# A change to a kernel

A Trainium2 kernel in Tile. Each change is traced through the code before it is run; then its result is given, and at the end why.

## The inputs

From the reference program:

~~~python
D_MODEL = 1024
BATCH = 1
SEQ = 256
DEPTH = 2
HEAD_DIM = 64
RWKV_HEADS = 8
RWKV_DIM = RWKV_HEADS * HEAD_DIM
DECAY_LORA = 64
ICLR_LORA = 64
GATE_LORA = 128
GA_Q_HEADS = 8
GA_KV_HEADS = 2
WA_Q_HEADS = 8
WA_KV_HEADS = 2
WINDOW = 128
BLOCK = 128
GRID_W = 64
ROPE_THETA = 10000.0
D_FF = 2816
N_BRANCH = 3
NORM_EPS = 1e-6
LNX_EPS = HEAD_DIM * 1e-5
NEG_INF = -1e30
RWKV_SPLITS = (RWKV_DIM, RWKV_DIM, RWKV_DIM, DECAY_LORA, DECAY_LORA, ICLR_LORA, ICLR_LORA, GATE_LORA)
RWKV_COLS = 3 * RWKV_DIM + 2 * DECAY_LORA + 2 * ICLR_LORA + GATE_LORA
GA_COLS = (GA_Q_HEADS + 2 * GA_KV_HEADS) * HEAD_DIM
WA_COLS = (WA_Q_HEADS + 2 * WA_KV_HEADS) * HEAD_DIM
GATE_COLS = N_BRANCH * D_MODEL
IN_COLS = RWKV_COLS + GA_COLS + WA_COLS + GATE_COLS
kernel_name = 'hybrid_rwkv7_axial_gqa_swa_macaron'
~~~

The reference program's inputs, by name, type and shape:

~~~text
x: float32 [1, 256, 1024]
ffn1_norm: float32 [2, 1024]
ffn1_w_up: float32 [2, 1024, 5632]
ffn1_w_down: float32 [2, 2816, 1024]
mix_norm: float32 [2, 1024]
w_in: float32 [2, 1024, 6528]
rwkv_mu: float32 [2, 1920]
rwkv_w0: float32 [2, 2, 512]
rwkv_w2: float32 [2, 2, 64, 512]
rwkv_a0: float32 [2, 2, 512]
rwkv_a2: float32 [2, 2, 64, 512]
rwkv_g2: float32 [2, 128, 512]
rwkv_k_k: float32 [2, 512]
rwkv_k_a: float32 [2, 512]
rwkv_r_k: float32 [2, 8, 64]
rwkv_lnx_g: float32 [2, 512]
rwkv_lnx_b: float32 [2, 512]
ga_q_norm: float32 [2, 64]
ga_k_norm: float32 [2, 64]
wa_sink: float32 [2, 8]
w_o_rwkv: float32 [2, 512, 1024]
w_o_ga: float32 [2, 512, 1024]
w_o_wa: float32 [2, 512, 1024]
w_out: float32 [2, 1024, 1024]
ffn2_norm: float32 [2, 1024]
ffn2_w_up: float32 [2, 1024, 5632]
ffn2_w_down: float32 [2, 2816, 1024]
final_norm: float32 [1024]
~~~

## The kernel

This version passes the check below. Parts that the changes do not touch are left out, as marked.

~~~python
from contextlib import ExitStack
import numpy as np
import concourse.bass as bass
import concourse.tile as tile
from concourse import mybir
F32 = mybir.dt.float32
F32R = mybir.dt.float32r
AF = mybir.ActivationFunctionType
ALU = mybir.AluOpType
AX = mybir.AxisListType
PSUM = bass.MemoryType.PSUM
D = 1024
S = 256
DFF = 2816
EPS = 1e-6
NRAW, NHI, NLO = 4, 4, 4
class Net:
    def __init__(self, ctx, tc, a, out):
        self.tc, self.nc, self.a, self.out = tc, tc.nc, a, out
        nc = tc.nc
        self.base = ctx.enter_context(tc.tile_pool(name="base", bufs=1))
        self.wp = ctx.enter_context(tc.tile_pool(name="wp", bufs=1))
        self.ps = ctx.enter_context(tc.tile_pool(name="ps", bufs=4, space=PSUM))
        b = self.base
        self.x = b.tile([128, 2, D], F32, name="x_res")
        self.hT = [b.tile([128, 8, S], F32R, name=f"hT{i}") for i in range(2)]
        self.ident = b.tile([128, 128], F32, name="ident")
        self.mhalf = b.tile([128, 16], F32, name="mhalf")
        nc.gpsimd.memset(self.mhalf, -0.5)
        self.first = True
    def load_x(self):
        nc, a = self.nc, self.a
        for t in range(2):
            for j in range(2):
                nc.sync.dma_start(out=self.x[:, t, 512 * j:512 * j + 512],
                                  in_=a["x"][0, 128 * t:128 * t + 128, 512 * j:512 * j + 512])
        nc.sync.dma_start(out=self.ident, in_=a["c_ident"])
    def unit(self, *srcs, lo_engine=None):
        nc = self.nc
        raw = self.wp.tile([128, 1024], F32, name="w_raw", tag="w_raw", bufs=NRAW)
# ... lines 41 to 51 left out
        hi = self.wp.tile([128, 1024], F32R, name="w_hi", tag="w_hi", bufs=NHI)
        lo = self.wp.tile([128, 1024], F32R, name="w_lo", tag="w_lo", bufs=NLO)
# ... lines 54 to 56 left out
    def mm3(self, out, xT, k, ts, wu, ws, start, stop):
        mm = self.nc.tensor.matmul
        xh, xl = xT[0][:, k, ts], xT[1][:, k, ts]
        wh, wl = wu[0][:, ws], wu[1][:, ws]
        mm(out, xh, wh, start=start, stop=False)
        mm(out, xh, wl, start=False, stop=False)
        mm(out, xl, wh, start=False, stop=stop)
    def acc(self, shape, name):
        return self.ps.tile(shape, F32, name=name, tag="acc", bufs=4)
    def bank(self, shape, name):
        return self.ps.tile(shape, F32, name=name, tag="aux", bufs=4)
    def split_T(self, src, n, dst, k0, ts, scale=1.0):
        nc = self.nc
        for j in range(0, n, 4):
            m = min(4, n - j)
            p = self.bank([128, 512], "tp")
            for i in range(m):
                nc.tensor.transpose(p[:, 128 * i:128 * i + 128], src[:, 128 * (j + i):128 * (j + i) + 128], self.ident)
            pv = p[:, :128 * m].rearrange("p (k t) -> p k t", k=m)
            self.split(pv, dst[0][:, k0 + j:k0 + j + m, ts], dst[1][:, k0 + j:k0 + j + m, ts], scale)
    def split(self, pv, hi, lo, scale=1.0):
        nc = self.nc
        nc.scalar.activation(hi, pv, AF.Copy, scale=scale)
        if scale == 1.0:
            nc.vector.tensor_tensor(lo, pv, hi.bitcast(F32), ALU.subtract)
        else:
            nc.vector.scalar_tensor_tensor(lo, pv, scale, hi.bitcast(F32), ALU.mult, ALU.subtract)
    def gain(self, src, alloc):
        t = alloc()
        self.nc.sync.dma_start(out=t[:, 0:D], in_=src.unsqueeze(0).to_broadcast([128, D]))
        return t
    def normed(self, t, g):
        nc = self.nc
        h = g[:, D * (t + 1):D * (t + 2)]
        ss = self.wp.tile([128, 1], F32, name="ss", tag="ss", bufs=2)
        rs = self.wp.tile([128, 1], F32, name="rs", tag="rs", bufs=2)
        nc.scalar.activation(h, self.x[:, t, :], AF.Square, accum_out=ss)
        nc.gpsimd.tensor_scalar(ss, ss, 1.0 / D, EPS, ALU.mult, ALU.add)
        nc.gpsimd.tensor_tensor(rs, ss, self.mhalf[:, 0:1], ALU.pow)
        nc.vector.scalar_tensor_tensor(h, self.x[:, t, :], rs, g[:, 0:D], ALU.mult, ALU.mult)
        return h
    def norm_T(self, t, g):
        self.split_T(self.normed(t, g), 8, self.hT, 0, slice(128 * t, 128 * t + 128))
    def store(self, t, g):
        self.nc.sync.dma_start(out=self.out[0, 128 * t:128 * t + 128, :], in_=self.normed(t, g))
    def follow(self, nxt, alloc):
        g = self.gain(nxt, alloc)
        last = len(nxt.shape) == 1 and nxt is self.a["final_norm"]
        return (lambda t: self.store(t, g)) if last else (lambda t: self.norm_T(t, g))
    def down(self, yT, w, nk, scale, then, tail=4):
        nc = self.nc
        acc = [[self.acc([128, 512], f"dn{t}{h}") for h in range(2)] for t in range(2)]
        held = []
# ... lines 110 to 124 left out
    def ffn(self, l, which, nxt, head=None):
        nc, a, tc = self.nc, self.a, self.tc
        wu, wd = a[f"{which}_w_up"][l], a[f"{which}_w_down"][l]
        with tc.tile_pool(name="ffn", bufs=1) as fp:
            sgv = [[fp.tile([128, 512], F32, name=f"{n}{i}") for i in range(3)] for n in ("sg", "av")]
            aT = [fp.tile([128, 22, S], F32R, name=f"aT{i}") for i in range(2)]
            alloc = lambda: fp.tile([128, 3 * D], F32, name="gh")
# ... lines 132 to 135 left out
            for g in range(6):
                ng = 512 if g < 5 else 256
                def one(kind, first):
                    res = [self.acc([128, 512], f"up{kind}{t}") for t in range(2)]
                    units = []
# ... lines 141 to 165 left out
                for t in range(2):
                    sg, av = sgv[0][(2 * g + t) % 3], sgv[1][(2 * g + t) % 3]
                    nc.scalar.activation(sg[:, :ng], gate[t][:, gs], AF.Silu)
                    nc.vector.tensor_tensor(av[:, :ng], sg[:, :ng], up[t][:, us], ALU.mult)
                    self.split_T(av, ng // 128, aT, 4 * g, slice(128 * t, 128 * t + 128))
            self.down(aT, wd, 22, 0.5, self.follow(nxt, alloc))
KAP = float(np.exp(-0.5))
R_MU, R_W0, R_A0, R_KK, R_KA, R_RK, R_LG, R_LB, R_N = 0, 15, 23, 31, 35, 39, 43, 47, 51
PARTS = [("rwkv_mu", 15), ("rwkv_w0", 8), ("rwkv_a0", 8), ("rwkv_k_k", 4), ("rwkv_k_a", 4), ("rwkv_r_k", 4), ("rwkv_lnx_g", 4), ("rwkv_lnx_b", 4)]
QKV0, GATE0 = 1920, 3456
def load_consts(n):
    nc, a, b = n.nc, n.a, n.base
    n.mask = b.tile([128, 128], F32, name="mask")
    n.eye2 = b.tile([128, 64], F32, name="eye2")
    n.bones = b.tile([128, 128], F32, name="bones")
    n.hsel = b.tile([128, 2], F32, name="hsel")
    n.scanm = b.tile([128, 520], F32, name="scanm")
    for t, nm in ((n.mask, "c_mask"), (n.eye2, "c_eye2"), (n.bones, "c_bones"), (n.hsel, "c_hsel"), (n.scanm, "c_scan")):
        nc.scalar.dma_start(out=t, in_=a[nm])
class Mixer:
    def __init__(self, n, l, mp):
        self.n, self.l, self.mp, self.nc, self.a = n, l, mp, n.nc, n.a
    def t(self, shape, name, tag=None, bufs=1, dt=F32):
        return self.mp.tile(shape, dt, name=name, tag=tag or name, bufs=bufs)
    def params(self):
        nc, l, a, n = self.nc, self.l, self.a, self.n
        rows = self.t([R_N, 128], "prow", tag="LR")
        r = 0
        for nm, k in PARTS:
            src = a[nm][l]
            if len(src.shape) == 2:
                src = src.rearrange("h c -> (h c)")
            nc.scalar.dma_start(out=rows[r:r + k, :], in_=src.rearrange("(n p) -> n p", p=128))
            r += k
        pp = n.bank([128, 512], "parp")
        nc.tensor.transpose(pp[:, :R_N], rows, n.ident[:R_N, :R_N])
        par = self.t([128, R_N], "par")
        nc.vector.tensor_copy(par, pp[:, :R_N])
        self.par = par
        self.c1 = self.t([128, 15], "c1")
        self.c2 = self.t([128, 15], "c2")
        self.wa0h = self.t([128, 16], "wa0h")
        self.kah = self.t([128, 4], "kah")
        self.ka1 = self.t([128, 4], "ka1m")
        v = nc.gpsimd.tensor_scalar
        v(self.c1, par[:, 0:15], -1.0, 1.0, ALU.mult, ALU.add)
        v(self.c2, par[:, 0:15], 0.5, None, ALU.mult)
        v(self.wa0h, par[:, 15:31], 0.5, None, ALU.mult)
        v(self.kah, par[:, R_KA:R_KA + 4], 0.5, None, ALU.mult)
        v(self.ka1, par[:, R_KA:R_KA + 4], -0.5, 1.0, ALU.mult, ALU.add)
        self.w2 = self.t([128, 512], "w2")
        self.a2 = self.t([128, 512], "a2")
        self.g2 = self.t([128, 512], "g2")
        nc.scalar.dma_start(out=self.w2, in_=a["rwkv_w2"][l].rearrange("d j c -> (d j) c"))
        nc.scalar.dma_start(out=self.a2, in_=a["rwkv_a2"][l].rearrange("d j c -> (d j) c"))
        nc.scalar.dma_start(out=self.g2, in_=a["rwkv_g2"][l])
    def proj(self, c0, first=False, lo=None):
        n, w = self.n, self.a["w_in"][self.l]
        res = [n.acc([128, 512], f"pj{t}") for t in range(2)]
        units = []
        for kp in range(4):
            u = n.unit(w[256 * kp:256 * kp + 256, c0:c0 + 512].rearrange("(k p) c -> p k c", p=128), lo_engine=lo)
            units.append(u)
            if not first:
                for kk in range(2):
                    for t in range(2):
                        k = 2 * kp + kk
                        n.mm3(res[t], n.hT, k, slice(128 * t, 128 * t + 128), u, slice(512 * kk, 512 * kk + 512), k == 0, k == 7)
        if first:
            for t in range(2):
                for k in range(8):
                    n.mm3(res[t], n.hT, k, slice(128 * t, 128 * t + 128), units[k // 2], slice(512 * (k % 2), 512 * (k % 2) + 512), k == 0, k == 7)
        return res
    def qkv(self):
        nc = self.nc
        att = self.t([128, 16 * 256], "att", tag="Z")
        self.qk = att[:, 0:3072].rearrange("p (t c) -> p t c", t=2)
        self.kT = att[:, 3072:3584].rearrange("p (k s) -> p k s", k=2)
        self.rope = att[:, 3584:4096].rearrange("p (i t c) -> p i t c", i=4, t=2)
        nc.scalar.dma_start(out=self.rope, in_=self.a["c_rope"].rearrange("i p t c -> p i t c"))
        at2 = self.t([128, 16 * 256], "at2", tag="LR")
        self.t2 = at2[:, 0:640]
        self.qT = at2[:, 640:1664].rearrange("p (k s) -> p k s", k=4)
        self.P = [at2[:, 1664 + 512 * i:2176 + 512 * i].rearrange("p (t s) -> p t s", t=2) for i in range(2)]
        self.PT = [at2[:, 2688 + 512 * i:3200 + 512 * i].rearrange("p (t s) -> p t s", t=2) for i in range(2)]
        self.wam = at2[:, 3712:3968]
        self.sm = at2[:, 3968:4096]
        at3 = self.t([128, 8 * 256], "at3", tag="LA")
        self.cg = at3[:, 0:512].rearrange("p (i t c) -> p i t c", i=4, t=2)
        self.gq = at3[:, 512:640].rearrange("p (i c) -> p i c", i=2)
        self.sink = at3[:, 640:648]
        self.t1 = at3[:, 704:1344]
        nc.scalar.dma_start(out=self.wam, in_=self.a["c_wam"])
        nc.scalar.dma_start(out=self.gq[:, 0, :], in_=self.a["ga_q_norm"][self.l].unsqueeze(0).to_broadcast([128, 64]))
        nc.scalar.dma_start(out=self.gq[:, 1, :], in_=self.a["ga_k_norm"][self.l].unsqueeze(0).to_broadcast([128, 64]))
        nc.scalar.dma_start(out=self.sink, in_=self.a["wa_sink"][self.l].unsqueeze(0).to_broadcast([128, 8]))
        for i in range(2):
            g = self.gq[:, i, :]
            nc.gpsimd.tensor_tensor(self.cg[:, 2 * i], self.rope[:, 0], g.unsqueeze(1).to_broadcast([128, 2, 64]), ALU.mult)
            gs = g.rearrange("p (r h f) -> p r h f", r=2, h=2)
            for t in range(2):
                so = self.cg[:, 2 * i + 1, t].rearrange("p (r h f) -> p r h f", r=2, h=2)
                si = self.rope[:, 1, t].rearrange("p (r h f) -> p r h f", r=2, h=2)
                for h in range(2):
                    nc.gpsimd.tensor_tensor(so[:, :, h], si[:, :, h], gs[:, :, 1 - h], ALU.mult)
        for i in range(3):
            r = self.proj(QKV0 + 512 * i, first=(i == 0))
            for t in range(2):
                nc.scalar.activation(self.qk[:, t, 512 * i:512 * i + 512], r[t], AF.Copy)
    def attention(self, kind):
        nc, n = self.nc, self.n
        V = nc.vector
        o = 768 * kind
        qk = self.qk
        if kind == 0:
            ss = self.sm[:, 0:20].rearrange("p (t h) -> p t h", t=2)
            rs = self.sm[:, 20:40].rearrange("p (t h) -> p t h", t=2)
            for t in range(2):
                nc.scalar.activation(self.t1, qk[:, t, 0:640], AF.Square)
                V.tensor_reduce(ss[:, t], self.t1.rearrange("p (h c) -> p h c", c=64), AX.X, ALU.add)
            nc.gpsimd.tensor_scalar(self.sm[:, 0:20], self.sm[:, 0:20], 1.0 / 64, EPS, ALU.mult, ALU.add)
            nc.gpsimd.tensor_tensor(self.sm[:, 20:40], self.sm[:, 0:20], n.mhalf[:, 0:1].to_broadcast([128, 20]), ALU.pow)
        for t in range(2):
            x = qk[:, t, o:o + 640]
            xh = x.rearrange("p (h c) -> p h c", c=64)
            t2h = self.t2.rearrange("p (h c) -> p h c", c=64)
            if kind == 0:
                secs = [(0, 8, self.cg[:, 0, t], self.cg[:, 1, t]), (8, 10, self.cg[:, 2, t], self.cg[:, 3, t])]
                nr, f = 2, 16
            else:
                secs = [(0, 10, self.rope[:, 2, t], self.rope[:, 3, t])]
                nr, f = 1, 32
            for h0, h1, C, Sn in secs:
                m = h1 - h0
                for r in range(nr):
                    for h in range(2):
                        dst = slice(32 * r + f * h, 32 * r + f * h + f)
                        src = slice(32 * r + f * (1 - h), 32 * r + f * (1 - h) + f)
                        V.tensor_tensor(t2h[:, h0:h1, dst], xh[:, h0:h1, src], Sn[:, dst].unsqueeze(1).to_broadcast([128, m, f]), ALU.mult)
                nc.gpsimd.tensor_tensor(xh[:, h0:h1, :], xh[:, h0:h1, :], C.unsqueeze(1).to_broadcast([128, m, 64]), ALU.mult)
            V.tensor_tensor(x, x, self.t2, ALU.add)
            if kind == 0:
                V.tensor_tensor(xh, xh, rs[:, t].unsqueeze(2).to_broadcast([128, 10, 64]), ALU.mult)
        for t in range(2):
            ts = slice(128 * t, 128 * t + 128)
            p = n.bank([128, 512], "qTp")
            for j in range(4):
# ... lines 313 to 315 left out
            nc.tensor.transpose(p[:, :128], qk[:, t, o + 512:o + 640], n.ident)
            nc.scalar.activation(self.kT[0:64, 0, ts], p[0:64, :128], AF.Copy)
            nc.scalar.activation(self.kT[64:128, 0, ts], p[0:64, :128], AF.Copy)
            V.tensor_copy(self.kT[0:64, 1, ts], p[64:128, :128])
            V.tensor_copy(self.kT[64:128, 1, ts], p[64:128, :128])
        yT = [self.t([128, 4, S], f"yT{i}", tag=f"yT{i}", bufs=2, dt=F32R) for i in range(2)]
        sm = self.sm
        yps = {}
        def soft(h):
            pr, e, kv = h // 2, h % 2, h // 4
            ep = slice(64 * e, 64 * e + 64)
            sc = n.bank([128, 2, 256], "sc")
            for t in range(2):
                nc.tensor.matmul(sc[:, t, :], self.qT[ep, pr, 128 * t:128 * t + 128], self.kT[ep, kv, :], start=True, stop=True)
            if kind == 1:
                mid = sc.rearrange("p t s -> p (t s)")[:, 128:384]
                V.tensor_tensor(mid, mid, self.wam, ALU.add)
            c = 40 + 8 * (h % 4)
            mx, nm, den = sm[:, c:c + 2], sm[:, c + 2:c + 4], sm[:, c + 4:c + 6]
            V.tensor_reduce(mx, sc, AX.X, ALU.max)
            if kind == 1:
                V.scalar_tensor_tensor(nm, mx, 0.125, self.sink[:, h:h + 1].to_broadcast([128, 2]), ALU.mult, ALU.max)
                V.tensor_scalar(nm, nm, -1.0, None, ALU.mult)
            else:
                V.tensor_scalar(nm, mx, -0.125, None, ALU.mult)
            P = self.P[h % 2]
            for t in range(2):
                nc.scalar.activation(P[:, t, :], sc[:, t, :], AF.Exp, scale=0.125, bias=nm[:, t:t + 1], accum_out=den[:, t:t + 1])
            if kind == 1:
                es = sm[:, c + 6:c + 8]
                nc.scalar.activation(es, nm, AF.Exp, bias=self.sink[:, h:h + 1])
                V.tensor_tensor(den, den, es, ALU.add)
            V.reciprocal(den, den)
            for t in range(2):
                V.tensor_scalar(P[:, t, :], P[:, t, :], den[:, t:t + 1], None, ALU.mult)
        def pv(h):
            pr, e, kv = h // 2, h % 2, h // 4
            ep = slice(64 * e, 64 * e + 64)
            P = self.P[h % 2]
            pt = n.bank([128, 2, 256], "ptp")
            for t in range(2):
                for kt in range(2):
                    nc.tensor.transpose(pt[:, kt, 128 * t:128 * t + 128], P[:, t, 128 * kt:128 * kt + 128], n.ident)
            PT = self.PT[h % 2]
            nc.scalar.activation(PT, pt, AF.Copy)
            if e == 0:
                yps[pr] = n.bank([128, 512], "yp")
            yp = yps[pr]
            for kt in range(2):
                nc.tensor.matmul(yp[ep, :256], qk[:, kt, o + 640 + 64 * kv:o + 704 + 64 * kv], PT[:, kt, :], start=(kt == 0), stop=(kt == 1))
            if e == 1:
                n.split(yp[:, :256], yT[0][:, pr, :], yT[1][:, pr, :])
        soft(0)
        for h in range(8):
            if h < 7:
                soft(h + 1)
            pv(h)
        return yT
    def rwkv_proj(self):
        nc, n, w = self.nc, self.n, self.a["w_in"][self.l]
        self.RKV = self.t([128, 3, 4, S], "RKV")
        self.LG = self.t([128, 3, S], "LG")
        scr = self.t([128, 520], "projpad", tag="kd")
        pad = [scr[:, 260 * i:260 * i + 258] for i in range(2)]
        scr2 = self.t([128, 512], "projsum", tag="kas", bufs=2)
        shts = [scr2[:, 256 * i:256 * i + 256] for i in range(2)]
        for p in pad:
            nc.gpsimd.memset(p[:, 0:1], 0.0)
            nc.gpsimd.memset(p[:, 257:258], 0.0)
        i = 0
        for g in (3, 1, 0, 2):
            if g == 0:
                self.lora_act()
                self.kk_norm()
            nch = 3 if g == 3 else 4
            wd = 128 * nch
            acc = [n.acc([128, 512], f"rk{j}") for j in range(nch)]
            units = []
            for kp in range(4):
                u = n.unit(w[256 * kp:256 * kp + 256, 512 * g:512 * g + wd].rearrange("(k p) c -> p k c", p=128))
                units.append(u)
            for kp in range(4):
                for j in range(nch):
                    for kk in range(2):
                        k = 2 * kp + kk
                        wh, wl = (x[:, wd * kk + 128 * j:wd * kk + 128 * j + 128] for x in units[kp])
                        mm = nc.tensor.matmul
                        o = acc[j][:, :S]
                        mm(o, wh, n.hT[0][:, k, :], start=(k == 0), stop=False)
                        mm(o, wh, n.hT[1][:, k, :], start=False, stop=False)
                        mm(o, wl, n.hT[0][:, k, :], start=False, stop=(k == 7))
            for j in range(nch):
                ch = 4 * g + j
                dst = self.LG[:, j, :] if g == 3 else self.RKV[:, g, j, :]
                p = pad[i % 2]
                i += 1
                nc.scalar.activation(p[:, 1:257], acc[j][:, :S], AF.Copy)
                nc.scalar.activation(dst, acc[j][:, :S], AF.Copy, scale=self.c1[:, ch:ch + 1])
                tt = shts[i % 2]
                nc.gpsimd.tensor_tensor(tt, p[:, 0:256], p[:, 2:258], ALU.add)
                nc.vector.scalar_tensor_tensor(dst, tt, self.c2[:, ch:ch + 1], dst, ALU.mult, ALU.add)
    def lora_act(self):
        nc = self.nc
        nc.scalar.activation(self.LG[:, 0, :], self.LG[:, 0, :], AF.Tanh)
        nc.scalar.activation(self.LG[:, 2, :], self.LG[:, 2, :], AF.Tanh, scale=0.5)
        nc.vector.tensor_scalar(self.LG[:, 2, :], self.LG[:, 2, :], 0.5, 0.5, ALU.mult, ALU.add)
    def head_rsqrt(self, sq, npair, mul, add, floor, nm):
        nc, n = self.nc, self.n
        sp = n.bank([128, 512], "hs")
        W = 2 * npair
        for t in range(2):
            for p in range(npair):
                nc.tensor.matmul(sp[:, W * t + 2 * p:W * t + 2 * p + 2], sq[:, p, 128 * t:128 * t + 128], n.hsel, start=True, stop=True)
        ss = self.t([128, 16], "hss", bufs=2)
        nc.vector.tensor_scalar(ss[:, :2 * W], sp[:, :2 * W], mul, add, ALU.mult, ALU.max if floor else ALU.add)
        nc.gpsimd.tensor_tensor(ss[:, :2 * W], ss[:, :2 * W], n.mhalf[:, :2 * W], ALU.pow)
        rb = nm.rearrange("p (h c) -> p h c", c=64)
        nc.scalar.activation(rb, ss[:, :2 * W].unsqueeze(2).to_broadcast([128, 2 * W, 64]), AF.Copy)
        banks = []
        for p0 in range(0, npair, 2):
# ... lines 436 to 439 left out
            banks.append(b)
        return banks
    def kk_norm(self):
        nc = self.nc
        self.kkh = self.t([128, 4, S], "kkh")
        scr = self.t([128, 2048], "kkscr", tag="bk8")
        sq = scr[:, 0:1024].rearrange("p (a s) -> p a s", a=4)
        for p in range(4):
            nc.scalar.activation(self.kkh[:, p, :], self.RKV[:, 1, p, :], AF.Copy, scale=self.par[:, R_KK + p:R_KK + p + 1])
        nc.scalar.activation(sq, self.kkh, AF.Square)
        banks = self.head_rsqrt(sq, 4, 1.0, 1e-24, True, scr[:, 1024:2048])
        for i in range(2):
            v = self.kkh[:, 2 * i:2 * i + 2, :]
            nc.vector.scalar_tensor_tensor(v, banks[i], 0.5, v, ALU.mult, ALU.mult)
    def prep(self, hf):
        nc, n = self.nc, self.n
        V = nc.vector
        ps = slice(2 * hf, 2 * hf + 2)
        r, k, v = (self.RKV[:, i, ps, :] for i in range(3))
        kk = self.kkh[:, ps, :]
        self.BK = self.t([128, 16, 2, 64], "BK", tag="bk8")
        self.ARV = self.t([128, 16, 3, 64], "ARV")
        self.kas = self.t([128, 2, S], "kas", bufs=2)
        self.Wc = self.t([128, 2, 2, 4], "Wc", bufs=2)
        for d in range(2):
            def R(x):
                return (x if d == 0 else x[:, :, ::-1]).rearrange("p a (c t) -> p a c t", c=4)
            ds = slice(64 * d, 64 * d + 64)
            wp, ap = n.bank([128, 2, S], "lw"), n.bank([128, 2, S], "la")
            sw = self.t([128, 2, 4, 65], "sw")
            th = self.t([128, 2, S], "tha")
            nc.gpsimd.memset(sw[:, :, :, 0:1], 0.0)
            for pp in range(2):
                p = 2 * hf + pp
                cs = slice(128 * p, 128 * p + 128)
                nc.tensor.matmul(wp[:, pp, :], self.w2[ds, cs], self.LG[ds, 0, :], start=True, stop=True)
                nc.tensor.matmul(ap[:, pp, :], self.a2[ds, cs], self.LG[ds, 1, :], start=True, stop=True)
                rv = (lambda x: x) if d == 0 else (lambda x: x[:, ::-1])
                nc.scalar.activation(sw[:, pp, :, 1:65], rv(wp[:, pp, :]).rearrange("p (c t) -> p c t", c=4), AF.Tanh, scale=0.5, bias=self.wa0h[:, 4 * d + p:4 * d + p + 1])
                nc.scalar.activation(th[:, pp, :], rv(ap[:, pp, :]), AF.Tanh, scale=0.5, bias=self.wa0h[:, 8 + 4 * d + p:8 + 4 * d + p + 1])
            V.tensor_scalar(sw[:, :, :, 1:65], sw[:, :, :, 1:65], 1.0, None, ALU.add)
            flat = sw.rearrange("p a c t -> p (a c t)")
            cs = flat
            V.tensor_tensor_scan(cs, n.scanm, flat, 0.0, ALU.mult, ALU.add)
            E1 = self.t([128, 2, 4, 65], "E1")
            Wi = self.t([128, 2, 4, 64], "Wi")
            nc.scalar.activation(E1.rearrange("p a c t -> p (a c t)"), cs, AF.Exp, scale=-0.5 * KAP)
            nc.scalar.activation(Wi, cs.rearrange("p (a c t) -> p a c t", a=2, c=4)[:, :, :, 1:65], AF.Exp, scale=0.5 * KAP)
            nc.gpsimd.tensor_copy(self.Wc[:, d], E1[:, :, :, 64])
            gs = slice(8 * d, 8 * d + 8)
            g4 = lambda x: x.rearrange("p (a c) t -> p a c t", a=2)
            V.tensor_tensor(g4(self.ARV[:, gs, 0, :]), R(r), E1[:, :, :, 1:65], ALU.mult)
            for e in range(2):
                eh = slice(64 * e, 64 * e + 64)
                V.scalar_tensor_tensor(g4(self.ARV[eh, gs, 1 + e, :]), R(kk)[eh], -2.0, E1[eh, :, :, 0:64], ALU.mult, ALU.mult)
                nc.scalar.activation(g4(self.ARV[eh, gs, 2 - e, :]), R(v)[eh], AF.Copy)
            kd = self.t([128, 2, S], "kd")
            for pp in range(2):
                p = 2 * hf + pp
                V.tensor_scalar(kd[:, pp, :], th[:, pp, :], self.kah[:, p:p + 1], self.ka1[:, p:p + 1], ALU.mult, ALU.add)
            if d == 0:
                nc.gpsimd.tensor_copy(self.kas, kd)
            else:
                nc.gpsimd.tensor_tensor(self.kas, self.kas, kd[:, :, ::-1], ALU.add)
            kd4 = kd.rearrange("p a (c t) -> p a c t", c=4)
            th4 = th.rearrange("p a (c t) -> p a c t", c=4)
            V.tensor_tensor(kd4, R(k), kd4, ALU.mult)
            V.scalar_tensor_tensor(th4, th4, 1.0, Wi, ALU.add, ALU.mult)
            for e in range(2):
                eh = slice(64 * e, 64 * e + 64)
                V.tensor_tensor(g4(self.BK[eh, gs, e, :]), R(kk)[eh], th4[eh], ALU.mult)
                nc.gpsimd.tensor_tensor(g4(self.BK[eh, gs, 1 - e, :]), kd4[eh], Wi[eh], ALU.mult)
    def wkv(self, hf):
        nc, n = self.nc, self.n
        V, mm = nc.vector, nc.tensor.matmul
        BK, ARV = self.BK, self.ARV
        LA = self.t([128, 2, 16, 64], "LAt", tag="LA")
        LR = self.t([128, 2, 16, 128], "LRt", tag="LR")
        Z = self.t([128, 2, 16, 128], "Zt", tag="Z")
        E = [slice(0, 64), slice(64, 128)]
        for q in range(4):
            for e in range(2):
                b = n.bank([128, 4, 128], "Lp")
                for c in range(4):
                    g = 4 * q + c
                    mm(b[:, c, :], BK[E[e], g].rearrange("p a t -> p (a t)"), ARV[E[e], g, 0:2 + e:1 + e, :], start=True, stop=True)
                gs = slice(4 * q, 4 * q + 4)
                V.tensor_tensor(LA[:, e, gs, :], b[:, :, 64:128], n.mask[:, 64:128].unsqueeze(1).to_broadcast([128, 4, 64]), ALU.mult)
                V.tensor_tensor(LR[:, e, gs, 0:64], b[:, :, 0:64], n.mask[:, 0:64].unsqueeze(1).to_broadcast([128, 4, 64]), ALU.mult)
        for e in range(2):
            for i in range(2):
                gs = slice(8 * i, 8 * i + 8)
                b1, b2 = n.bank([128, 8, 64], "T1"), n.bank([128, 8, 64], "T2")
                for g in range(8):
                    idn = n.ident[E[e], E[e]]
                    nc.tensor.transpose(b1[:, g, :], BK[E[e], 8 * i + g].rearrange("p a t -> p (a t)"), idn)
                    nc.tensor.transpose(b2[:, g, :], ARV[E[e], 8 * i + g, 1:3, :].rearrange("p a t -> p (a t)"), idn)
                nc.scalar.activation(LR[:, e, gs, 64:128], b1, AF.Copy)
                nc.scalar.activation(Z[:, e, gs, 0:64], b2, AF.Copy)
        sst = self.t([128, 2, 32, 32], "sol", tag="bk8")
        sol = sst[:, 0]
        for e in range(2):
            for b in range(2):
                p0 = 64 * e + 32 * b
                src = LA[p0:p0 + 32, e, :, 32 * b:32 * b + 32].rearrange("p g t -> p t g").unsqueeze(2).to_broadcast([32, 32, 2, 16])
                V.transpose(sol[p0:p0 + 32], src)
        stmp = self.t([128, 240], "soltmp", tag="E1")
        for s in range(1, 31):
            m = 31 - s
            tmp = stmp
            tv = tmp[:, :m * s].rearrange("p (t c) -> p t c", t=m)
            V.tensor_tensor(tv, sol[:, s + 1:32, s:s + 1].to_broadcast([128, m, s]), sol[:, s:s + 1, 0:s].to_broadcast([128, m, s]), ALU.mult)
            V.tensor_tensor(sol[:, s + 1:32, 0:s], sol[:, s + 1:32, 0:s], tv, ALU.add)
        nc.gpsimd.memset(sol.rearrange("p t s -> p (t s)")[:, 0:1024:33], 1.0)
        TD = sst[:, 1]
        V.transpose(TD.rearrange("p g t -> p t g"), sol)
        Tn = self.t([128, 16, 32], "Tn", tag="kd")
        V.transpose(Tn, TD[:, 0:16, :])
        TT = self.TT
        for e in range(2):
            for b in range(2):
                p0 = 64 * e + 32 * b
                nc.scalar.activation(TT[p0:p0 + 32, :, 32 * b:32 * b + 32], TD[p0:p0 + 32, 0:16, :], AF.Copy)
        Gt = self.t([128, 16, 32], "Gt", tag="Wi")
        gp = n.bank([128, 16, 32], "gp")
        for g in range(16):
            for e in range(2):
                mm(gp[64 * e + 32:64 * e + 64, g, :], LA[64 * e:64 * e + 32, e, g, 32:64], Tn[64 * e:64 * e + 32, g, :], start=True, stop=True)
        for e in range(2):
            nc.scalar.activation(Gt[64 * e + 32:64 * e + 64], gp[64 * e + 32:64 * e + 64], AF.Copy)
        tp = n.bank([128, 16, 32], "tp2")
        for g in range(16):
            for e in range(2):
                mm(tp[64 * e:64 * e + 32, g, :], Gt[64 * e + 32:64 * e + 64, g, :], TD[64 * e + 32:64 * e + 64, g, :], start=True, stop=True)
        for e in range(2):
            V.tensor_copy(TT[64 * e:64 * e + 32, :, 32:64], tp[64 * e:64 * e + 32])
        for i in range(2):
            b = n.bank([128, 8, 64], "lv")
            for g in range(8):
                for e in range(2):
                    mm(b[E[e], g, :], LA[E[1 - e], e, 8 * i + g, :], Z[E[1 - e], e, 8 * i + g, 0:64], start=True, stop=True)
            for e in range(2):
                (V.tensor_copy if e else nc.scalar.copy)(Z[E[e], e, 8 * i:8 * i + 8, 64:128], b[E[e]])
        for q in range(4):
            b = n.bank([128, 4, 128], "tx")
            for c in range(4):
                for e in range(2):
                    mm(b[E[e], c, :], TT[E[e], 4 * q + c, :], Z[E[e], e, 4 * q + c, :], start=True, stop=True)
            for e in range(2):
                dst = Z[E[e], e, 4 * q:4 * q + 4, :].rearrange("p c (h t) -> p c h t", h=2)[:, :, ::-1, :]
                (V.tensor_copy if e else nc.scalar.copy)(dst, b[E[e]].rearrange("p c (h t) -> p c h t", h=2))
        for q in range(4):
            b = n.bank([128, 4, 128], "rm")
            for c in range(4):
                for e in range(2):
                    mm(b[E[e], c, :], Z[E[e], e, 4 * q + c, 64:128], LR[E[e], e, 4 * q + c, :], start=True, stop=True)
            gs = slice(4 * q, 4 * q + 4)
            V.tensor_tensor(ARV[:, gs, 0, :], ARV[:, gs, 0, :], b[:, :, 0:64], ALU.add)
            V.tensor_tensor(ARV[:, gs, 1, :], b[:, :, 64:128], n.eye2.unsqueeze(1).to_broadcast([128, 4, 64]), ALU.add)
        Ss = [None]
        for c in range(3):
            b = n.bank([128, 4, 64], "st")
            for e in range(2):
                for q in range(4):
                    g = 4 * q + c
                    mm(b[E[e], q, :], LR[:, e, g, 64:128], Z[:, e, g, 0:64], start=True, stop=(c == 0))
                    if c:
                        mm(b[E[e], q, :], ARV[E[e], g, 1, :], Ss[c][E[e], q, :], start=False, stop=True)
            s = LA[:, 0, 4 * c:4 * c + 4, :]
            V.tensor_tensor(s, b[:, :, :], self.Wc.rearrange("p d a c -> p (d a) c")[:, :, c:c + 1].to_broadcast([128, 4, 64]), ALU.mult)
            Ss.append(s)
        yb = []
        for d in range(2):
            b = n.bank([128, 2, 4, 64], "y")
            for e in range(2):
                for c in range(4):
                    for pp in range(2):
                        q = 2 * d + pp
                        g = 4 * q + c
                        o = b[E[e], pp, c, :]
                        mm(o, Z[:, e, g, 0:64], LR[:, e, g, 0:64], start=True, stop=(c == 0))
                        if c:
                            mm(o, Ss[c][E[e], q, :], ARV[E[e], g, 0, :], start=False, stop=True)
            yb.append(b.rearrange("p a c t -> p a (c t)"))
        self.pz = self.t([128, 4, 512], "pz", tag="Z")
        y = self.pz[:, 0].rearrange("p (a s) -> p a s", a=2)
        nc.scalar.activation(y, yb[1][:, :, ::-1], AF.Copy)
        V.tensor_tensor(y, y, yb[0], ALU.add)
        return y
    def post(self, hf, y, yT):
        nc, n = self.nc, self.n
        V, mm = nc.vector, nc.tensor.matmul
        ps = slice(2 * hf, 2 * hf + 2)
        r, k, v = (self.RKV[:, i, ps, :] for i in range(3))
        b = n.bank([128, 2, S], "mean")
        for pp in range(2):
            mm(b[:, pp, :], n.bones, y[:, pp, :], start=True, stop=True)
        V.tensor_tensor(y, y, b, ALU.subtract)
        sq, bon = (self.pz[:, i].rearrange("p (a s) -> p a s", a=2) for i in (1, 2))
        nc.scalar.activation(sq, y, AF.Square)
        rb = self.head_rsqrt(sq, 2, 1.0 / 64, 64 * 1e-5, False, self.pz[:, 3])[0]
        V.tensor_tensor(y, y, rb, ALU.mult)
        for pp in range(2):
            p = 2 * hf + pp
            V.tensor_scalar(y[:, pp, :], y[:, pp, :], self.par[:, R_LG + p:R_LG + p + 1], self.par[:, R_LB + p:R_LB + p + 1], ALU.mult, ALU.add)
            V.scalar_tensor_tensor(bon[:, pp, :], r[:, pp, :], self.par[:, R_RK + p:R_RK + p + 1], k[:, pp, :], ALU.mult, ALU.mult)
        nc.gpsimd.tensor_tensor(bon, bon, self.kas, ALU.mult)
        bb = n.bank([128, 2, S], "bonp")
        gb = n.bank([128, 2, S], "gatep")
        for pp in range(2):
            p = 2 * hf + pp
            mm(bb[:, pp, :], n.bones, bon[:, pp, :], start=True, stop=True)
            mm(gb[:, pp, :], self.g2[:, 128 * p:128 * p + 128], self.LG[:, 2, :], start=True, stop=True)
        V.scalar_tensor_tensor(bon, bb, 64.0, v, ALU.mult, ALU.mult)
        V.tensor_tensor(y, y, bon, ALU.add)
        V.tensor_tensor(y, y, gb, ALU.mult)
        n.split(y, yT[0][:, ps, :], yT[1][:, ps, :])
    def branch(self, j, yT, wo, last=False):
        nc, n = self.nc, self.n
        w = self.a[wo][self.l]
        for h in range(2):
            gt = self.proj(GATE0 + 1024 * j + 512 * h, lo=nc.gpsimd)
            th = []
            for t in range(2):
                x = self.t([128, 512], "gth", bufs=2)
                nc.scalar.activation(x, gt[t], AF.Tanh, scale=0.5)
                th.append(x)
            cs = slice(512 * h, 512 * h + 512)
            units = [n.unit(w[256 * kp:256 * kp + 256, cs].rearrange("(k p) c -> p k c", p=128), lo_engine=nc.gpsimd) for kp in range(2)]
            for t in range(2):
                r = n.acc([128, 512], "wo")
                for k in range(4):
                    n.mm3(r, yT, k, slice(128 * t, 128 * t + 128), units[k // 2], slice(512 * (k % 2), 512 * (k % 2) + 512), k == 0, k == 3)
                m = self.merged[:, t, cs]
                if j == 1:
                    nc.vector.scalar_tensor_tensor(m, th[t], 1.0, r, ALU.add, ALU.mult)
                else:
                    nc.vector.scalar_tensor_tensor(th[t], th[t], 1.0, r, ALU.add, ALU.mult)
                    nc.gpsimd.tensor_tensor(m, m, th[t], ALU.add)
    def run(self, nxt):
        n, nc = self.n, self.nc
        self.params()
        self.qkv()
        yb = self.attention(0)
        yc = self.attention(1)
        self.rwkv_proj()
        self.TT = self.t([128, 16, 64], "TT")
        nc.gpsimd.memset(self.TT, 0.0)
        self.merged = self.t([128, 2, D], "merged")
        ya = None
        for hf in range(2):
            self.prep(hf)
            y = self.wkv(hf)
            if ya is None:
                ya = [self.t([128, 4, S], f"yT{i}", tag=f"yT{i}", bufs=2, dt=F32R) for i in range(2)]
            self.post(hf, y, ya)
        self.branch(1, yb, "w_o_ga")
        self.branch(2, yc, "w_o_wa")
        self.branch(0, ya, "w_o_rwkv")
        for t in range(2):
            n.split_T(self.merged[:, t, :], 8, n.hT, 0, slice(128 * t, 128 * t + 128), 0.5)
        n.down(n.hT, self.a["w_out"][self.l], 8, 1.0, n.follow(nxt, lambda: self.t([128, 3 * D], "gh", tag="Z")))
def consts():
# ... lines 703 to 714 left out
    c["c_scan"] = np.tile(sc.reshape(1, 520), (128, 1))
    tok = np.arange(S)
    def tab(pos, dim):
        inv = (f(10000.0) ** (-np.arange(0, dim, 2, dtype=f) / f(dim))).astype(f)
        ang = pos.astype(f)[:, None] * inv[None, :]
        cs, sn = np.cos(ang).astype(f), np.sin(ang).astype(f)
        return np.concatenate([cs, cs], 1), np.concatenate([-sn, sn], 1)
    cr, sr = tab(tok // 64, 32)
    cc, sc2 = tab(tok % 64, 32)
# ... lines 724 to 727 left out
    c["c_wam"] = np.concatenate([np.where(j <= i, 0.0, -8e30), np.where(j >= i, 0.0, -8e30)], axis=1).astype(f)
    return c
def network(tc, a, out):
    with ExitStack() as ctx:
        n = Net(ctx, tc, a, out)
        n.load_x()
        load_consts(n)
        for l in range(2):
            n.ffn(l, "ffn1", a["mix_norm"][l], head=a["ffn1_norm"][0] if l == 0 else None)
            with tc.tile_pool(name="mix", bufs=1) as mp:
                Mixer(n, l, mp).run(a["ffn2_norm"][l])
            n.ffn(l, "ffn2", a["ffn1_norm"][1] if l == 0 else a["final_norm"])
_INS = ["x", "ffn1_norm", "ffn1_w_up", "ffn1_w_down", "mix_norm", "w_in", "rwkv_mu", "rwkv_w0", "rwkv_w2",
        "rwkv_a0", "rwkv_a2", "rwkv_g2", "rwkv_k_k", "rwkv_k_a", "rwkv_r_k", "rwkv_lnx_g", "rwkv_lnx_b",
        "ga_q_norm", "ga_k_norm", "wa_sink", "w_o_rwkv", "w_o_ga", "w_o_wa", "w_out",
        "ffn2_norm", "ffn2_w_up", "ffn2_w_down", "final_norm"]
def kernel(**inputs):
# ... lines 745 to 749 left out
    a = {k: nc.dram_tensor(f"in_{k}", feed[f"in_{k}"].shape, mybir.dt.from_np(feed[f"in_{k}"].dtype), kind="ExternalInput").ap() for k in _INS}
    for k, v in cst.items():
        a[k] = nc.dram_tensor(k, v.shape, mybir.dt.from_np(v.dtype), kind="ExternalInput").ap()
    feed.update(cst)
    out = nc.dram_tensor("out_0", (1, S, D), F32, kind="ExternalOutput").ap()
    with tile.TileContext(nc) as tc:
        network(tc, a, out)
    r = run_bass_kernel_spmd(nc, [feed], core_ids=[0])
    return r.results[0]["out_0"]
~~~

## The check

Each version is built for the chip and then run in the instruction-level simulator with its race detector on. The run must end, and the outputs must be finite and agree with the reference within bounds. A version can fail by a data race, a semaphore race, a deadlock, NaN or inf, wrong values, a read of memory that it has not written, or a refusal by the build. The simulator fills memory that was never written with NaN and refuses most reads of bytes that still belong to an earlier tile. Tile gives a tile its slot at its first write; tiles of one tag take their slots in the order in which the code first writes them, while other ready work may be reordered; a deadlock over slots is found when the kernel is built. The race detector takes semaphore waits and drains, with what follows from them, as order. Queue order serves between TensorE's matmuls and transposes, except in the row-tile case below; on another engine it does not order a compute instruction's write after an earlier compute instruction's read, whatever the distance. It also counts as data races, when nothing orders them, two engines on one PSUM bank and 32-partition quadrant, reads included; two matmuls from different row tiles of one tiling mode into one bank and quadrant; and two Pool instructions in which different Q7 cores both read or both write the same 16 partitions, the cores being counted from each operand's start partition. A wait on an engine's compute instruction covers its earlier compute instructions. Most reads of SBUF or PSUM bytes last written under another tensor's name are refused, padding included.

## Change 1, to the kernel above

~~~diff
--- before.py
+++ after.py
@@ -319,6 +319,7 @@
             V.tensor_copy(self.kT[0:64, 1, ts], p[64:128, :128])
             V.tensor_copy(self.kT[64:128, 1, ts], p[64:128, :128])
         yT = [self.t([128, 4, S], f"yT{i}", tag=f"yT{i}", bufs=2, dt=F32R) for i in range(2)]
+        self.yT[kind] = yT
         sm = self.sm
         yps = {}
         def soft(h):
@@ -365,13 +366,14 @@
                 nc.tensor.matmul(yp[ep, :256], qk[:, kt, o + 640 + 64 * kv:o + 704 + 64 * kv], PT[:, kt, :], start=(kt == 0), stop=(kt == 1))
             if e == 1:
                 n.split(yp[:, :256], yT[0][:, pr, :], yT[1][:, pr, :])
+        yield
         soft(0)
         for h in range(8):
             if h < 7:
                 soft(h + 1)
             pv(h)
-        return yT
-    def rwkv_proj(self):
+            yield
+    def rwkv_begin(self):
         nc, n, w = self.nc, self.n, self.a["w_in"][self.l]
         self.RKV = self.t([128, 3, 4, S], "RKV")
         self.LG = self.t([128, 3, S], "LG")
@@ -382,11 +384,10 @@
         for p in pad:
             nc.gpsimd.memset(p[:, 0:1], 0.0)
             nc.gpsimd.memset(p[:, 257:258], 0.0)
-        i = 0
-        for g in (3, 1, 0, 2):
-            if g == 0:
-                self.lora_act()
-                self.kk_norm()
+        self.pads, self.shts, self.npad = pad, shts, 0
+    def rwkv_proj(self, g):
+        nc, n, w = self.nc, self.n, self.a["w_in"][self.l]
+        if True:
             nch = 3 if g == 3 else 4
             wd = 128 * nch
             acc = [n.acc([128, 512], f"rk{j}") for j in range(nch)]
@@ -407,11 +408,11 @@
             for j in range(nch):
                 ch = 4 * g + j
                 dst = self.LG[:, j, :] if g == 3 else self.RKV[:, g, j, :]
-                p = pad[i % 2]
-                i += 1
+                i = self.npad = self.npad + 1
+                p = self.pads[i % 2]
                 nc.scalar.activation(p[:, 1:257], acc[j][:, :S], AF.Copy)
                 nc.scalar.activation(dst, acc[j][:, :S], AF.Copy, scale=self.c1[:, ch:ch + 1])
-                tt = shts[i % 2]
+                tt = self.shts[i % 2]
                 nc.gpsimd.tensor_tensor(tt, p[:, 0:256], p[:, 2:258], ALU.add)
                 nc.vector.scalar_tensor_tensor(dst, tt, self.c2[:, ch:ch + 1], dst, ALU.mult, ALU.add)
     def lora_act(self):
@@ -455,12 +456,7 @@
         nc, n = self.nc, self.n
         V = nc.vector
         ps = slice(2 * hf, 2 * hf + 2)
-        r, k, v = (self.RKV[:, i, ps, :] for i in range(3))
-        kk = self.kkh[:, ps, :]
-        self.BK = self.t([128, 16, 2, 64], "BK", tag="bk8")
-        self.ARV = self.t([128, 16, 3, 64], "ARV")
-        self.kas = self.t([128, 2, S], "kas", bufs=2)
-        self.Wc = self.t([128, 2, 2, 4], "Wc", bufs=2)
+        r, k = (self.RKV[:, i, ps, :] for i in range(2))
         for d in range(2):
             def R(x):
                 return (x if d == 0 else x[:, :, ::-1]).rearrange("p a (c t) -> p a c t", c=4)
@@ -485,6 +481,13 @@
             Wi = self.t([128, 2, 4, 64], "Wi")
             nc.scalar.activation(E1.rearrange("p a c t -> p (a c t)"), cs, AF.Exp, scale=-0.5 * KAP)
             nc.scalar.activation(Wi, cs.rearrange("p (a c t) -> p a c t", a=2, c=4)[:, :, :, 1:65], AF.Exp, scale=0.5 * KAP)
+            yield
+            if d == 0:
+                kk = self.kkh[:, ps, :]
+                self.BK = self.t([128, 16, 2, 64], "BK", tag="bk8")
+                self.ARV = self.t([128, 16, 3, 64], "ARV")
+                self.kas = self.t([128, 2, S], "kas", bufs=2)
+                self.Wc = self.t([128, 2, 2, 4], "Wc", bufs=2)
             nc.gpsimd.tensor_copy(self.Wc[:, d], E1[:, :, :, 64])
             gs = slice(8 * d, 8 * d + 8)
             g4 = lambda x: x.rearrange("p (a c) t -> p a c t", a=2)
@@ -492,7 +495,6 @@
             for e in range(2):
                 eh = slice(64 * e, 64 * e + 64)
                 V.scalar_tensor_tensor(g4(self.ARV[eh, gs, 1 + e, :]), R(kk)[eh], -2.0, E1[eh, :, :, 0:64], ALU.mult, ALU.mult)
-                nc.scalar.activation(g4(self.ARV[eh, gs, 2 - e, :]), R(v)[eh], AF.Copy)
             kd = self.t([128, 2, S], "kd")
             for pp in range(2):
                 p = 2 * hf + pp
@@ -509,6 +511,16 @@
                 eh = slice(64 * e, 64 * e + 64)
                 V.tensor_tensor(g4(self.BK[eh, gs, e, :]), R(kk)[eh], th4[eh], ALU.mult)
                 nc.gpsimd.tensor_tensor(g4(self.BK[eh, gs, 1 - e, :]), kd4[eh], Wi[eh], ALU.mult)
+            yield
+    def prep_v(self, hf):
+        nc = self.nc
+        v = self.RKV[:, 2, 2 * hf:2 * hf + 2, :]
+        for d in range(2):
+            x = (v if d == 0 else v[:, :, ::-1]).rearrange("p a (c t) -> p a c t", c=4)
+            gs = slice(8 * d, 8 * d + 8)
+            for e in range(2):
+                eh = slice(64 * e, 64 * e + 64)
+                nc.scalar.activation(self.ARV[eh, gs, 2 - e, :].rearrange("p (a c) t -> p a c t", a=2), x[eh], AF.Copy)
     def wkv(self, hf):
         nc, n = self.nc, self.n
         V, mm = nc.vector, nc.tensor.matmul
@@ -536,6 +548,7 @@
                     nc.tensor.transpose(b2[:, g, :], ARV[E[e], 8 * i + g, 1:3, :].rearrange("p a t -> p (a t)"), idn)
                 nc.scalar.activation(LR[:, e, gs, 64:128], b1, AF.Copy)
                 nc.scalar.activation(Z[:, e, gs, 0:64], b2, AF.Copy)
+        yield
         sst = self.t([128, 2, 32, 32], "sol", tag="bk8")
         sol = sst[:, 0]
         for e in range(2):
@@ -550,6 +563,7 @@
             tv = tmp[:, :m * s].rearrange("p (t c) -> p t c", t=m)
             V.tensor_tensor(tv, sol[:, s + 1:32, s:s + 1].to_broadcast([128, m, s]), sol[:, s:s + 1, 0:s].to_broadcast([128, m, s]), ALU.mult)
             V.tensor_tensor(sol[:, s + 1:32, 0:s], sol[:, s + 1:32, 0:s], tv, ALU.add)
+        yield
         nc.gpsimd.memset(sol.rearrange("p t s -> p (t s)")[:, 0:1024:33], 1.0)
         TD = sst[:, 1]
         V.transpose(TD.rearrange("p g t -> p t g"), sol)
@@ -573,6 +587,7 @@
                 mm(tp[64 * e:64 * e + 32, g, :], Gt[64 * e + 32:64 * e + 64, g, :], TD[64 * e + 32:64 * e + 64, g, :], start=True, stop=True)
         for e in range(2):
             V.tensor_copy(TT[64 * e:64 * e + 32, :, 32:64], tp[64 * e:64 * e + 32])
+        yield
         for i in range(2):
             b = n.bank([128, 8, 64], "lv")
             for g in range(8):
@@ -596,6 +611,7 @@
             gs = slice(4 * q, 4 * q + 4)
             V.tensor_tensor(ARV[:, gs, 0, :], ARV[:, gs, 0, :], b[:, :, 0:64], ALU.add)
             V.tensor_tensor(ARV[:, gs, 1, :], b[:, :, 64:128], n.eye2.unsqueeze(1).to_broadcast([128, 4, 64]), ALU.add)
+        yield
         Ss = [None]
         for c in range(3):
             b = n.bank([128, 4, 64], "st")
@@ -625,7 +641,8 @@
         y = self.pz[:, 0].rearrange("p (a s) -> p a s", a=2)
         nc.scalar.activation(y, yb[1][:, :, ::-1], AF.Copy)
         V.tensor_tensor(y, y, yb[0], ALU.add)
-        return y
+        self.y = y
+        yield
     def post(self, hf, y, yT):
         nc, n = self.nc, self.n
         V, mm = nc.vector, nc.tensor.matmul
@@ -678,21 +695,47 @@
                     nc.gpsimd.tensor_tensor(m, m, th[t], ALU.add)
     def run(self, nxt):
         n, nc = self.n, self.nc
+        self.yT = {}
+        def go(g, k=1):
+            for _ in range(k):
+                next(g, None)
         self.params()
         self.qkv()
-        yb = self.attention(0)
-        yc = self.attention(1)
-        self.rwkv_proj()
         self.TT = self.t([128, 16, 64], "TT")
         nc.gpsimd.memset(self.TT, 0.0)
+        self.rwkv_begin()
+        A, B, P = self.attention(0), self.attention(1), self.prep(0)
+        go(A)
+        self.rwkv_proj(3)
+        go(A, 3)
+        self.lora_act()
+        go(P)
+        self.rwkv_proj(1)
+        go(A, 3)
+        self.kk_norm()
+        self.rwkv_proj(0)
+        go(A, 2)
+        go(B, 2)
+        go(P, 2)
+        self.rwkv_proj(2)
+        go(B, 3)
+        go(P)
+        go(B, 9)
+        go(P, 9)
+        self.prep_v(0)
         self.merged = self.t([128, 2, D], "merged")
-        ya = None
-        for hf in range(2):
-            self.prep(hf)
-            y = self.wkv(hf)
-            if ya is None:
-                ya = [self.t([128, 4, S], f"yT{i}", tag=f"yT{i}", bufs=2, dt=F32R) for i in range(2)]
-            self.post(hf, y, ya)
+        ya = [self.t([128, 4, S], f"yT{i}", tag=f"yT{i}", bufs=2, dt=F32R) for i in range(2)]
+        W, P = self.wkv(0), self.prep(1)
+        go(W, 2)
+        go(P)
+        go(W, 9)
+        go(P, 9)
+        self.prep_v(1)
+        y0 = self.y
+        self.post(0, y0, ya)
+        go(self.wkv(1), 9)
+        self.post(1, self.y, ya)
+        yb, yc = self.yT[0], self.yT[1]
         self.branch(1, yb, "w_o_ga")
         self.branch(2, yc, "w_o_wa")
         self.branch(0, ya, "w_o_rwkv")
~~~

### Trace

1. The diff, hunk by hunk.
 - `attention` stores `self.yT[kind] = yT` and becomes a generator. It has one `yield` before `soft(0)` and one after each `pv(h)`, nine in all.
 - `rwkv_proj` is split. `rwkv_begin` holds RKV, LG, `projpad` (tag "kd") and `projsum` (tag "kas"). `rwkv_proj(g)` handles one column group, with `self.npad` as the counter.
 - `prep` becomes a generator. BK, ARV, kas and Wc are now taken after the first `yield`, when `d == 0`. There are two yields per `d`, four in all.
 - The v copies move to `prep_v`.
 - `wkv` gains yields after the transposes, after the solve, after TT, after the `rm` loop, and at the end. It sets `self.y`.
 - `run` interleaves A, B, P and W. `prep(1)`'s first part now sits inside `wkv(0)`.

2. Do the generators run to their ends?
 - A gets 1+3+3+2 = 9 nexts, which is nine yields, so `pv(7)` is done.
 - B gets 2+3+9, enough for its nine.
 - P for half 0 gets 1, 2, 1, then 9. Its four yields are reached at the first `go(P)` (d=0 middle), `go(P, 2)` (d=0 end, d=1 middle) and the next `go(P)` (d=1 end).
 - W gets 2 then 9, past its five yields. `wkv(1)` gets 9.
 - `next(g, None)` absorbs exhaustion. All code is traced.

3. Names before use.
 - `self.yT = {}` is set before A starts.
 - `kk` is bound in `if d == 0` and remains local for d=1.
 - `self.TT` is made before any `wkv`.
 - `lora_act` runs after `rwkv_proj(3)`, and the first `go(P)` reads LG after that.
 - `kk_norm` follows `rwkv_proj(1)`, which writes `RKV[:, 1]`. `prep` d=0's second part reads `RKV[:, 0]` after `rwkv_proj(0)`.
 - `prep_v` reads `RKV[:, 2]` after `rwkv_proj(2)`, before `wkv(0)` starts. `wkv(0)` reads ARV columns 1 and 2, which `prep` and `prep_v` fill.
 Every read has a writer earlier in the code.

4. Tag "kd" with one slot. The code order of first writes is `projpad` (memsets in `rwkv_begin`), then `kd` for half 0 d=0 inside `go(P, 2)`. However, `rwkv_proj(2)` comes after that and still writes and reads `self.pads`. Does this lock? The `kd` write must wait for projpad's release, which depends on `rwkv_proj(2)`'s accesses. Those need hT, weight units, "acc" banks, `c1`, `c2`, `RKV[:, 2]` and `projsum`. None is a result of `kd`. `projsum` holds one of the two "kas" slots and half 0's kas takes the other. Ready work may be reordered ahead of a blocked write, so `rwkv_proj(2)` can go first. There is no cycle here.

5. Same question for the yT tags with `bufs=2`. Three tiles share each tag: A's, B's and `ya`. `ya` waits for A's tile, which `branch(1, yb, ...)` reads later in the code. That branch needs hT, `yb`, "acc" banks and units, and writes `merged`; it does not read `ya`. It can be scheduled ahead, so this wait is satisfiable.

6. Tag "bk8" in half 0. `kkscr` is written in `kk_norm`, then BK (half 0) in `go(P, 2)`, then `sst` in `wkv(0)`. `kkscr`'s users are all in `kk_norm`. BK's readers are the `Lp` matmuls and the `T1` transposes, all before `sst`. This order closes.

7. Now the interleave in `wkv(0)`: `go(W, 2)`, `go(P)`, `go(W, 9)`, `go(P, 9)`.
 - `go(W, 2)` runs up to the yield after the solve loop. It takes LA, LR, Z, `sst` (bk8) and `stmp` (tag "E1").
 - `go(P)` starts `prep(1)` with d=0. It writes `sw`, `tha`, `E1` and `Wi`, then stops at the middle yield.
 - E1: `stmp`'s last use is in the solve loop, before `go(P)`, so `E1` of half 1 gets its slot.
 - Wi: the previous holder is half 0's d=1 `Wi`, finished in `prep(0)`, so half 1's `Wi` takes the single slot.

8. Tag "Wi" next. `go(W, 9)` continues in `wkv(0)` with `Gt = self.t([128, 16, 32], "Gt", tag="Wi")`. `t` defaults to `bufs=1`, and `Wi = self.t([128, 2, 4, 64], "Wi")` uses the same tag. Code order of first writes on this tag is therefore Wi(half 1, d=0), Gt, Wi(half 1, d=1). Gt's first write, `nc.scalar.activation(Gt[64 * e + 32:64 * e + 64], gp[...], AF.Copy)`, needs Wi(half 1, d=0) released.

9. Who still uses Wi(half 1, d=0)? Two kinds of line after the middle yield, run by `go(P, 9)`:
 `V.scalar_tensor_tensor(th4, th4, 1.0, Wi, ALU.add, ALU.mult)` and `nc.gpsimd.tensor_tensor(g4(self.BK[eh, gs, 1 - e, :]), kd4[eh], Wi[eh], ALU.mult)`.
 Could those be reordered ahead of Gt, as in steps 4 and 5? The second writes half 1's BK, whose tag "bk8" has one slot.

10. That slot belongs to `sst` of `wkv(0)`. `TD = sst[:, 1]` is read by `mm(tp[64 * e:64 * e + 32, g, :], Gt[...], TD[...], ...)`. That matmul reads Gt. The chain is:
 - Gt's write waits for Wi's release;
 - Wi's release waits for the Pool write into BK of half 1;
 - that write waits for `sst`'s release;
 - `sst`'s release waits for the `tp` matmul;
 - the `tp` matmul waits for Gt's write.
 The cycle closes, and no reordering breaks it.

11. Is there a second slot or a different pool that would dissolve it? Both tiles come from `self.mp` through `t`. The diff leaves the Gt line, the Wi line and the `sst` line unchanged, all without `bufs`. Could Gt be written first? Tiles of one tag are first written in code order, and Wi comes first. Even if only ARV is considered, half 1's ARV (one slot) waits for half 0's ARV, which `st` and `y` still read after results that depend on Gt. That is a second blocking path, since the BK write's `kd4` shares `prep(1)`'s phase. The passing code ran all of `wkv(0)` before `prep(1)`, so Gt was written, read and released before Wi of half 1 existed.

12. Remaining places. Aux banks: `prep(1)`'s `lw` and `la` are read by its Tanh lines in the same phase, so they are freed. `tha` and `sw` have no other tags sharing them. Wc and kas have two slots and are rebound after `wkv(0)` ends. Space: no tag is new and no tile grows. The left-out lines of `unit`, `head_rsqrt`, `attention` and the rest of `wkv`'s surroundings are not needed for the cycle.

13. Weighing. The slot waits in steps 4 and 5 can be met by reordering. The cycle in step 10 is on every schedule, rests only on printed lines, and is found while the kernel is built, before any simulated race or value could appear. The forecast is a deadlock over slots between tags "Wi" and "bk8".

Verdict before the run: it deadlocks (chance of passing: 3 in 100).

### Result

The version deadlocked.

~~~text
DeadlockException: Deadlock detected!
Tile ARV_3409 (needed by I-3459, InstActivation from kernel.py::523) is waiting for a slot of tag 'ARV' (without tag= or offset=, a tile's tag is its name) of pool 'mix' (bufs=1); all of that tag's slots are held by ARV_2524.
Tile pz_3405 (needed by I-3484, InstTensorScalarPtr from kernel.py::662) is waiting for a slot of tag 'Z' of pool 'mix' (bufs=1); all of that tag's slots are held by Zt_2874.
Tile Gt_3104 (needed by I-3138, InstActivation from kernel.py::583) is waiting for a slot of tag 'Wi' of pool 'mix' (bufs=1); all of that tag's slots are held by Wi_3093.
Tile BK_3408 (needed by I-3422, InstTensorTensor from kernel.py::512) is waiting for a slot of tag 'bk8' of pool 'mix' (bufs=1); all of that tag's slots are held by sol_3011.
Tile w_hi_4688 (needed by I-4690, InstActivation from kernel.py::54) is waiting for a slot of tag 'w_hi' (without tag= or offset=, a tile's tag is its name) of pool 'wp' (bufs=4); all of that tag's slots are held by w_hi_4608, w_hi_4614, w_hi_4652, w_hi_4670.
Tile w_raw_4802 (needed by I-4803, InstDMACopy from kernel.py::50) is waiting for a slot of tag 'w_raw' (without tag= or offset=, a tile's tag is its name) of pool 'wp' (bufs=4); all of that tag's slots are held by w_raw_4686, w_raw_4704, w_raw_4726, w_raw_4732.
If the tiles on a line above must be live at the same time, raise bufs= for their tag or give some of them another tag.
  line 798, in kernel: with tile.TileContext(nc) as tc:
~~~

## Trying a fix

Step 10 found the cycle: Gt_3104 waits on tag Wi held by Wi_3093, and BK_3408 on bk8 held by sol_3011. Gt needs another tag. Step 12 missed that `prep(1)` rebinds `self.kas` before `post(0)` reads it; the repair passes each half's tile.

~~~diff
--- before.py
+++ after.py
@@ -575,5 +575,5 @@
                 p0 = 64 * e + 32 * b
                 nc.scalar.activation(TT[p0:p0 + 32, :, 32 * b:32 * b + 32], TD[p0:p0 + 32, 0:16, :], AF.Copy)
-        Gt = self.t([128, 16, 32], "Gt", tag="Wi")
+        Gt = self.t([128, 16, 32], "Gt", tag="kas", bufs=2)
         gp = n.bank([128, 16, 32], "gp")
         for g in range(16):
@@ -644,5 +644,5 @@
         self.y = y
         yield
-    def post(self, hf, y, yT):
+    def post(self, hf, y, yT, kas):
         nc, n = self.nc, self.n
         V, mm = nc.vector, nc.tensor.matmul
@@ -661,5 +661,5 @@
             V.tensor_scalar(y[:, pp, :], y[:, pp, :], self.par[:, R_LG + p:R_LG + p + 1], self.par[:, R_LB + p:R_LB + p + 1], ALU.mult, ALU.add)
             V.scalar_tensor_tensor(bon[:, pp, :], r[:, pp, :], self.par[:, R_RK + p:R_RK + p + 1], k[:, pp, :], ALU.mult, ALU.mult)
-        nc.gpsimd.tensor_tensor(bon, bon, self.kas, ALU.mult)
+        nc.gpsimd.tensor_tensor(bon, bon, kas, ALU.mult)
         bb = n.bank([128, 2, S], "bonp")
         gb = n.bank([128, 2, S], "gatep")
@@ -730,10 +730,11 @@
         go(P)
         go(W, 9)
+        kas0 = self.kas
         go(P, 9)
         self.prep_v(1)
         y0 = self.y
-        self.post(0, y0, ya)
+        self.post(0, y0, ya, kas0)
         go(self.wkv(1), 9)
-        self.post(1, self.y, ya)
+        self.post(1, self.y, ya, self.kas)
         yb, yc = self.yT[0], self.yT[1]
         self.branch(1, yb, "w_o_ga")
~~~

Tag "kas" has two slots of 2 KiB, the size of Gt, so space stays the same. The order becomes projsum, kas of half 0, Gt, kas of half 1, Gt: each Gt finds a slot freed by projsum or by `post(0)`, and neither depends on it. Half 0's product gets its own kas. The remaining risk is a race or another fault in the interleaving, which the deadlock hid; a pass is more likely than not. Chance of passing: 80 in 100.

The patched version passed the check.

The pass confirms that no deadlock over slots is left and that the values agree. It does not prove the `kas` hunks, which no run tested alone, and the patched version was not run on a chip. The patch cures the fault and keeps the interleaving. It adds waits: half 0's `Gt` waits for the last uses of `projsum`, half 1's `kas` waits for the reads of half 0's `Gt`, and half 1's `Gt` waits for `post(0)` to read half 0's `kas`. No other printed place needs mending.

## Why change 1 failed

The deciding rule comes from the check's statement: tiles of one tag are first written in code order, so with one slot the next tile waits for the last use of the one before. Ready work can pass a blocked write only if it does not need that write's result. Before the change, `wkv(0)` was traced whole ahead of `prep(1)`, and `post(0)` ran before `self.kas` was rebound.

On a chip. The build stops while the instructions are being ordered, so no program exists and nothing reaches a chip.

The trace in hindsight. The forecast was right, and steps 8 to 10 decided it.

Step 11 is false in "That is a second blocking path": `Wi`'s readers after the yield write `th4` and BK and take no ARV operand, so half 1's ARV waits without holding `Wi`.

Step 12's "rebound after `wkv(0)` ends" is true of kas but does not clear it, since `post(0)` reads it later still. Without the patched version's `kas0`, half 0 would be multiplied by half 1's tile, and wrong values would likely follow; no run showed them.

To carry over. When a stage is interleaved into another that shares tags with it, list each tag's first writes in the new code order against its number of slots, and follow what the remaining uses of each holder themselves wait for, slots included. Also check each `self.` name that the moved stage rebinds against its later readers.
